# A change to a kernel

A Trainium2 kernel in raw Bass. Each change is traced through the code before it is run; then its result is given, and at the end why.

## The inputs

From the reference program:

~~~python
D_MODEL = 1024
BATCH = 1
SEQ = 1024
DEPTH = 1
GRID_W = 64
CTX_LEN = 256
D_MIX = D_MODEL
D_ATTN = D_MIX // 2
D_POOL = D_MIX - D_ATTN
MLA_HEADS = 4
QK_NOPE_DIM = 128
QK_ROPE_DIM = 64
QK_HEAD_DIM = QK_NOPE_DIM + QK_ROPE_DIM
V_HEAD_DIM = D_ATTN // MLA_HEADS
Q_LORA_RANK = 256
KV_LORA_RANK = 128
ROPE_AXIS_DIM = QK_ROPE_DIM // 2
ROPE_BASE = 10000.0
POOL_WINDOWS = (2, 4, 8, 16)
POOL_GROUPS = len(POOL_WINDOWS)
POOL_GROUP_DIM = D_POOL // POOL_GROUPS
Q_BLOCK = 128
NORM_EPS = 1e-6
OFF_CQ = 0
OFF_CKV = OFF_CQ + Q_LORA_RANK
OFF_KR = OFF_CKV + KV_LORA_RANK
OFF_GA = OFF_KR + QK_ROPE_DIM
OFF_PIN = OFF_GA + D_ATTN
OFF_GP = OFF_PIN + D_POOL
D_IN_PROJ = OFF_GP + D_POOL
DEPTH_2 = 2
N_EVEN = (DEPTH_2 + 1) // 2
N_ODD = DEPTH_2 // 2
CHUNK = 64
EPS = 1e-6
RET_HEADS = 4
RET_DV = D_MODEL // 2 // RET_HEADS
RET_DK = RET_DV
GLA_HEADS = 4
GLA_DV = D_MODEL // 2 // GLA_HEADS
GLA_DK = GLA_DV // 2
GLA_RANK = 16
GLA_TAU = 16.0
AB_IN = sum(AB_SIZES)
HGRN_DK = 128
def setup_inputs(seed=0):
    out = dict(first_inputs(seed))
    for name, value in second_inputs(seed + 1).items():
        if name != "x":
            out[name + "_2"] = value
    return out
def setup_inputs(seed=0):
    import zlib
    import numpy as np
    out = dict(_drawn_inputs(seed))
    spreads = {}
    factors = {'ctx': 6.634,
     'c_ctx': 3.5,
     'b_mod': 3.04,
     'q_lora_g': 8.0,
     'kv_lora_g': 6.098,
     'q_norm_g': 8.0,
     'k_norm_g': 8.0,
     'pool_scale': 2.733,
     'norm_mix_g_2': 2.807,
     'norm_ffn_g_2': 7.829,
     'final_norm_g_2': 8.098,
     'gla_b_a2_2': 3.723,
     'ret_norm_g_2': 21.721,
     'gla_norm_g_2': 8.0,
     'hgrn_lb_logits_2': 7.348,
     'hgrn_norm_g_2': 24.822}
    for name, (base, spread) in spreads.items():
        noise = np.random.default_rng([zlib.crc32(name.encode()), seed]).standard_normal(out[name].shape)
        drawn = base * np.exp(spread * noise) if base else spread * noise
        out[name] = __import__('jax').numpy.asarray(drawn.astype(out[name].dtype))
    for name, factor in factors.items():
        out[name] = (out[name] * factor).astype(out[name].dtype)
    return out
~~~

## The kernel

This version passes the check below. Parts that the changes do not touch are left out, as marked.

~~~python
import math
from contextlib import ExitStack, contextmanager
import numpy as np
import concourse.bass as bass
from concourse import mybir
P = 128
F32 = mybir.dt.float32
I32 = mybir.dt.int32
U32 = mybir.dt.uint32
ALU = mybir.AluOpType
ACT = mybir.ActivationFunctionType
AX = mybir.AxisListType
ds = bass.ds
D = 1024
T = 1024
CTX = 256
NT = T // P
NC_T = CTX // P
KD = D // P
# ... lines 20 to 23 left out
LR = LORA_Q + LORA_KV + ROPE
# ... lines 25 to 27 left out
D_FF = 2816
FF_T = D_FF // P
NE = 8
E_FF = 3584
EF_T = E_FF // P
UNIT = 512
WIDTHS = (192, 240, 248, 256, 264, 272, 288, 352, 512)
MAX_UNITS = (2 * T + NE * (UNIT - 1)) // UNIT
SLOTS = MAX_UNITS * UNIT
LEVELS = (64, 32, 16, 8, 4, 2, 1)
# ... lines 38 to 43 left out
def shape_constants():
# ... lines 45 to 49 left out
    row, col = np.repeat(np.arange(T // 64, dtype=f), 64), np.tile(np.arange(64, dtype=f), T // 64)
# ... lines 51 to 63 left out
    right = [np.concatenate([np.arange(b + s, b + 2 * s) for b in range(0, P, 2 * s)]) for s in LEVELS]
# ... lines 65 to 68 left out
def stage(nc, name, *sems):
    handles = [nc.alloc_semaphore(f"{name}_{s}") for s in sems]
    with nc.Block() as block:
        yield (block, *handles)
    nc.clear_and_free_semaphores(handles)
    nc.all_engine_barrier()
# ... lines 75 to 77 left out
    def at(self, off, *shape):
        n = math.prod(shape)
        ap = self.t[:, off:off + n]
        if len(shape) == 2:
            return ap.rearrange("p (a b) -> p a b", a=shape[0])
        if len(shape) == 3:
            return ap.rearrange("p (a b c) -> p a b c", a=shape[0], b=shape[1])
        return ap
# ... lines 86 to 89 left out
def credit(eng, sem, n):
    eng.nop().then_inc(sem, n)
# ... lines 92 to 148 left out
def project(nc, g, name, K, groups, w_src, nb, wbufs, evac, early=(), then=None, early_sem=0):
    early_by = [(b + early_sem, g.n_early[b + early_sem]) for b in early]
    G = len(groups)
# ... lines 152 to 154 left out
    with stage(nc, name, "w0", "w1", "mm", "ev0", "ev1") as (block, w0, w1, mm, ev0, ev1):
        landed, emptied = (w0, w1), (ev0, ev1)
# ... lines 157 to 221 left out
def blocks_of(w, c0, width):
    v = w.rearrange("(k p) n -> p k n", p=P)
    return lambda n: v[:, :, ds(c0 + n * width, width)] if not isinstance(n, int) else v[:, :, c0 + n * width:c0 + (n + 1) * width]
def front_stage(nc, g, I):
    A = g.arena
# ... lines 227 to 230 left out
    w0, w1, w_lr = A.at(8192, KD, 512), A.at(12288, KD, 512), A.at(12288, KD, LR)
# ... lines 232 to 245 left out
    W = T + PAD
    pt, s2, s4, inv = A.at(12288, 4, W), A.at(43584, W), A.at(44624, W), A.at(45664, T)
# ... lines 248 to 263 left out
        before = [min(FILL, n + n // 2) for n in (i, i + 1)]
# ... lines 265 to 269 left out
    with stage(nc, "front", *names) as (block, cvec, rest, x0, x1, x2, x3, x4, x5, x6, x7, x8, x9, m0, m1, m2, m3, m4, m5, m6, m7, m_gate, w_l, w_ga, w_gp, w_pin,
# ... lines 271 to 275 left out
        def _(sp):
# ... lines 277 to 305 left out
            for j in range(FILL):
                t, half = j % NT, j // NT
# ... lines 308 to 326 left out
        def _(pe):
# ... lines 328 to 376 left out
            def filler(j):
                t, half = j % NT, j // NT
# ... lines 379 to 468 left out
        def _(dve):
# ... lines 470 to 589 left out
            def branch(n):
# ... lines 591 to 594 left out
                to = g.br[:, :, 512 + f * P:512 + (f + 1) * P]
                V.tensor_tensor(to, to, g.ps[:, 2:4, :].rearrange("p a (t n) -> p (a t) n", n=P), ALU.mult).then_inc(y_taken, 1)
            for i, f in enumerate(F_ORDER):
# ... lines 598 to 601 left out
                while n < width:
                    to = bufs[step % 2]
# ... lines 604 to 616 left out
        def _(act):
# ... lines 618 to 634 left out
            def take_low_rank(t):
                act.wait_ge(lr_mm, t + 1)
                bank = g.ps[:, 6 + t % 2, :]
# ... lines 638 to 690 left out
def attention_stage(nc, g, I):
    A = g.arena
# ... lines 693 to 703 left out
    KEPT = NT - 2
# ... lines 705 to 713 left out
    with stage(nc, "attn", *names) as (block, w_in, x_in, sc, halved, neg, exped, tr_done, ev_done, pv, o_done, bt_tr, bt_taken, co_done, co_taken, xadded, root, xs_made, n_tr, n_taken, n_st, ht_in):
# ... lines 715 to 734 left out
        def _(pe):
# ... lines 736 to 755 left out
            def turn(p, a, i):
                u = 2 * p + a
                k0, k1 = pieces[i]
# ... lines 759 to 765 left out
            def values(p, a, i):
                h, u = 2 * (p % 2) + a, 2 * p + a
                k0, k1 = pieces[i]
# ... lines 769 to 857 left out
        def _(dve):
# ... lines 859 to 868 left out
            def take(p, a, i):
                u = 2 * p + a
                k0, k1 = pieces[i]
                dve.wait_ge(tr_done, 3 * u + i + 1)
                if u:
                    dve.wait_ge(pv, u)
                V.tensor_copy(pt[:, k0 * P:k1 * P], g.ps[:, 5, 0:(k1 - k0) * P]).then_inc(ev_done, 1)
# ... lines 876 to 887 left out
            def residual(t, n):
                dve.wait_ge(co_done, 2 * t + n + 1)
                half, own = slice(n * 512, (n + 1) * 512), g.br[:, t, n * 512:(n + 1) * 512]
# ... lines 891 to 900 left out
            def take_norm(t, i):
# ... lines 902 to 904 left out
                to = made[:, 4 * i:4 * i + 4, :] if t < KEPT else ht[:, 4 * i:4 * i + 4, t * P:(t + 1) * P]
# ... lines 906 to 942 left out
        def _(act):
# ... lines 944 to 951 left out
            def norm(t):
                act.wait_ge(xadded, 2 * t + 2)
                nc.scalar.activation(g.br[:, t, :], g.x[:, t, :], ACT.Square, accum_out=ss[:, t:t + 1])
                act.drain()
                nc.scalar.activation(sq[:, t:t + 1], ss[:, t:t + 1], ACT.Sqrt, scale=1.0 / D, bias=g.eps[:, 0:1]).then_inc(root, 1)
# ... lines 957 to 966 left out
def project_one_reader(nc, g, name, K, groups, w_src, nb, wbufs, evac, early=(), write_after=None):
    G, NB = len(groups), 8
    assert nb % 2 == 0 and G % NB == 0
    early_by = [(b, g.n_early[b]) for b in early]
    with stage(nc, name, "w0", "w1", "mm", "ev") as (block, w0, w1, mm, ev):
        landed = (w0, w1)
        @block.sync
        def _(sp):
            for b in range(2):
                if b in early:
                    credit(sp, landed[b], 16)
                else:
                    sp.dma_start(wbufs[b], w_src(b)).then_inc(landed[b], 16)
            if nb > 2:
                with sp.Fori(1, nb // 2) as i:
                    for b in range(2):
                        sp.wait_ge(mm, i * (2 * G) + (b - 1) * G)
                        sp.dma_start(wbufs[b], w_src(i * 2 + b)).then_inc(landed[b], 16)
        @block.tensor
        def _(pe):
            for b, n in early_by:
                pe.wait_ge(g.early[b], n)
            with pe.Fori(0, nb // 2) as i:
                for b in range(2):
                    pe.wait_ge(landed[b], i * 16 + 16)
                    for j in range(G):
                        pe.wait_ge(ev, i * (2 * G) + (b * G + j + 1))
                        for k in range(K):
                            lhsT, rhs, out = groups[j](wbufs[b], k, g.ps[:, j % NB, :])
                            last = nc.tensor.matmul(out, lhsT, rhs, start=(k == 0), stop=(k == K - 1))
                        last.then_inc(mm, 1)
        @block.vector
        def _(dve):
            credit(dve, ev, NB)
            if write_after is not None:
                dve.wait_ge(*write_after)
            with dve.Fori(0, nb // 2) as i:
# ... lines 1004 to 1014 left out
def ffn_stage(nc, g, I, xt):
    A = g.arena
    w_gate, w_up, w_down = (I[n].rearrange("a k n -> (a k) n") for n in ("ffn_w_gate_2", "ffn_w_up_2", "ffn_w_down_2"))
    wg, wu = blocks_of(w_gate, 0, P), blocks_of(w_up, 0, P)
# ... lines 1019 to 1034 stand in the diff
    def quarter(i, j):
        return down_rows[:, (i - 1) * K:i * K, (j - 1) * 512:j * 512]
    def hidden_of(i, j, t, k0=0, k1=K):
        t0 = (2 - i) * 512 + t * P
        return h[:, (j - 1) * K + k0:(j - 1) * K + k1, t0:t0 + P]
# ... lines 1040 to 1046 stand in the diff
        if m in (4, 5, 1):
            return high[:, k, :]
        return low[k // 4][:, k % 4, :]
    LS_BY, made = {}, 1
    for n in range(STEPS):
        if ORDER[n // 4] not in (4, 3):
            made += 1
# ... lines 1054 to 1061 stand in the diff
            def load(n, b):
                sp.dma_start(buf[b][:, :, 0:P], wg(n)).then_inc(landed[b], 16)
                sp.dma_start(buf[b][:, :, P:2 * P], wu(n)).then_inc(landed[b], 16)
            def load_piece(i, j, q):
                k0, k1 = PIECES[q]
                sp.dma_start(spare[:, 0:k1 - k0, :], quarter(i, j)[:, k0:k1, :]).then_inc(piece, 16)
# ... lines 1068 to 1085 stand in the diff
                load_piece(1, 2, q)
            sp.wait_ge(piece_used, 3)
            load_piece(1, 1, 0)
            sp.wait_ge(dn_done, 8)
            sp.dma_start(high, quarter(2, 2)).then_inc(b22, 16)
            sp.wait_ge(dn_done, 12)
            for q in range(3):
                load_low(1, 2, q, b12)
            sp.dma_start(dead, quarter(2, 1)).then_inc(b21_again, 16)
            for q in (1, 2):
                sp.wait_ge(piece_used, 3 + q)
                load_piece(1, 1, q)
            sp.wait_ge(piece_used, 6)
            load_piece(2, 2, 0)
            for q in (1, 2):
                sp.wait_ge(piece_used, 6 + q)
                load_piece(2, 2, q)
            sp.wait_ge(dn_done, 20)
            sp.wait_ge(piece_used, 9)
            for b in range(2):
                sp.dma_start(g.w[b], w_next(b)).then_inc(g.early[b], 16)
            for t in range(NT):
                sp.wait_ge(xadded, finished(t))
                sp.dma_start(g.x_dram[t * P:(t + 1) * P, :], g.x[:, t, :]).then_inc(g.moved[0], 16)
        @block.tensor
        def _(pe):
            def first_up(b):
                for a in range(2):
                    for k in range(KD):
                        last = nc.tensor.matmul(g.ps[:, 4 * b + 2 + a, :], g.first_up[b][:, k, a * P:(a + 1) * P], xt[:, k, 512:T], start=(k == 0), stop=(k == KD - 1))
                return last
            pe.wait_ge(g.begun, 4)
# ... lines 1118 to 1148 stand in the diff
                last.then_inc(dn_done, 1)
            def turn_norm(m):
                b = 4 + 2 * (m % 2)
                pe.wait_ge(xs_made, m + 1)
                if m >= 2:
                    pe.wait_ge(n_taken, m - 1)
                for k in range(KD):
                    last = nc.tensor.transpose(g.ps[:, b + k // 4, (k % 4) * P:(k % 4 + 1) * P], xs[m % 2][:, k * P:(k + 1) * P], g.ident)
                last.then_inc(n_tr, 1)
            for n in range(STEPS):
                down(n)
                if n >= 24:
                    for m in range(max(0, 2 * (n - 24) - 1), 2 * (n - 24) + 1):
                        turn_norm(m)
# ... lines 1163 to 1173 stand in the diff
                    act.wait_ge(n_tr, m - 1)
                nc.scalar.activation(xs[m % 2], g.x[:, t, :], ACT.Square, accum_out=ss[:, t:t + 1])
                act.drain()
                nc.scalar.activation(sq[:, t:t + 1], ss[:, t:t + 1], ACT.Sqrt, scale=1.0 / D, bias=g.eps[:, 0:1]).then_inc(root, 1)
# ... lines 1178 to 1188 stand in the diff
                if n >= 2 and n < 24:
# ... lines 1190 to 1196 stand in the diff
            def add(n):
# ... lines 1198 to 1203 stand in the diff
                last.then_inc(xadded, 1)
            def add_piece(i, q, to):
                k0, k1 = PIECES[q]
                dve.wait_ge(piece, 16 * (3 * i + q + 1))
                own = low[q] if to is low else to[:, k0:k1, :]
                V.tensor_tensor(own, own, spare[:, 0:k1 - k0, :], ALU.add).then_inc(piece_used, 1)
                if q == 2:
                    dve.drain().then_inc(combined, 1)
            def take_from_high(q):
                k0, k1 = PIECES[q]
                dve.wait_ge(b21, 16)
                dve.wait_ge(b11, 48)
                V.tensor_tensor(high[:, k0:k1, :], high[:, k0:k1, :], low[q], ALU.subtract)
                if q == 2:
                    dve.drain().then_inc(combined, 1)
            def take_from_low(q):
                k0, k1 = PIECES[q]
                dve.wait_ge(b22, 16)
                dve.wait_ge(b12, 48)
                V.tensor_tensor(low[q], low[q], high[:, k0:k1, :], ALU.subtract)
                if q == 2:
                    dve.drain().then_inc(combined, 1)
            def scaled(m):
                t = NORMS[m]
                dve.wait_ge(root, m + 1)
                V.reciprocal(rs[:, t:t + 1], sq[:, t:t + 1])
                dve.drain()
                V.tensor_scalar(xs[m % 2], g.x[:, t, :], rs[:, t:t + 1], None, ALU.mult).then_inc(xs_made, 1)
            def take_norm(m):
                b, t = 4 + 2 * (m % 2), NORMS[m]
# ... lines 1234 to 1252 stand in the diff
                if n + 2 < STEPS and ORDER[(n + 2) // 4] in LEFT:
                    sum_tokens(n + 2)
                if n == 1:
                    take_from_high(0)
# ... lines 1257 to 1268 left out
                if 18 <= n < 21:
                    if n == 18:
                        dve.wait_ge(b21_again, 16)
# ... lines 1272 to 1288 left out
def mixer_zero_stage(nc, g, I):
    A = g.arena
# ... lines 1291 to 1293 left out
    S = L + 2
# ... lines 1295 to 1318 left out
    gate = [A.at(47104 + 1024 * b, D) for b in range(2)]
# ... lines 1320 to 1348 left out
    names = ("consts", "pos_in", "w0", "w1", "wg0", "wg1", "wo0", "wo1", "mm", "v_taken", "ba_taken", "b_taken", "zed", "ln_made", "la_made",
# ... lines 1350 to 1352 left out
             "trk", "kd_made", "kdv", "o_done", "root", "og_made", "ot_tr", "ot_ready", "gg_done", "gate_made",
             "co_done", "xadded", "root1", "xs_made", "n1t", "ht_taken")
    with stage(nc, "m0", *names) as (block, consts, pos_in, w0, w1, wg0, wg1, wo0, wo1, mm, v_taken, ba_taken, b_taken, zed, ln_made, la_made,
                                     floated, pos_tr, angles, tables, rot_taken, rotated, turned, tr_taken,
                                     vout0, vout1, bout0, bout1, laout0, laout1, qout0, qout1, tout0, tout1, kout0, kout1, kout2,
                                     z_in0, z_in1, g_made, ekd, ek_exp, ek_made, e1, eq_made, diff, ex, ql_made, sc, picked,
                                     trk, kd_made, kdv, o_done, root, og_made, ot_tr, ot_ready, gg_done, gate_made,
                                     co_done, xadded, root1, xs_made, n1t, ht_taken):
        w_in, wg_in, wo_in, z_in = (w0, w1), (wg0, wg1), (wo0, wo1), (z_in0, z_in1)
# ... lines 1362 to 1367 stand in the diff
                    sp.wait_ge(b_out[b], 16 * 4)
                    sp.wait_ge(la_out[b], 16 * 2)
                sp.wait_ge(q_out[c % 2], 16 * (c // 2 + 1))
                sp.wait_ge(t_out[c % 2], 16 * (c // 2 + 1))
# ... lines 1372 to 1375 left out
            sp.dma_start(wba, blocks_of(w, 3584, 16)(0)).then_inc(consts, 16)
# ... lines 1377 to 1387 left out
            sp.dma_start(wb[0], blocks_of(w, 0, 512)(0)).then_inc(w_in[0], 16)
# ... lines 1389 to 1393 left out
            sp.dma_start(wb[1], blocks_of(w, 512, 512)(0)).then_inc(w_in[1], 16)
# ... lines 1395 to 1403 left out
            sp.dma_start(wg[0], blocks_of(w, 1536, 512)(0)).then_inc(wg_in[0], 16)
            sp.dma_start(wg[1], blocks_of(w, 3072, 512)(0)).then_inc(wg_in[1], 16)
            for s in range(24):
                if s == 8:
                    sp.wait_ge(mm, ROT + 8)
                    sp.dma_start(wb[0], blocks_of(w, 2560, 512)(0)).then_inc(w_in[0], 16)
                if s == 16:
                    sp.wait_ge(mm, BVAL)
                    sp.dma_start(wo[0], blocks_of(w_ab, 0, 512)(0)).then_inc(wo_in[0], 16)
# ... lines 1413 to 1418 left out
                elif 10 <= s < 18:
# ... lines 1420 to 1425 left out
                    load_chunk((s - 18) // 2)
            sp.wait_ge(mm, BVAL + 8)
            sp.dma_start(wo[1], blocks_of(w_ab, 0, 512)(1)).then_inc(wo_in[1], 16)
            for c in range(NT):
# ... lines 1430 to 1439 stand in the diff
                if p < 6:
                    pass
                elif p < 14:
                    pe.wait_ge(v_taken, p - 5)
                elif p < 16:
                    pe.wait_ge(ba_taken, p - 13)
                elif p < 24:
                    pe.wait_ge(b_taken, p - 15)
                elif p < 28:
                    pe.wait_ge(zed, p - 23)
                elif p < 44:
# ... lines 1451 to 1453 left out
                for k in range(K):
                    last = nc.tensor.matmul(g.ps[0:rows_out, p % 6, :], lhsT(k), rhs(k), start=(k == 0), stop=(k == K - 1))
# ... lines 1456 to 1465 left out
            def pair_free(n):
# ... lines 1467 to 1469 left out
                elif i == 3:
# ... lines 1471 to 1473 left out
            def scores(c, i):
# ... lines 1475 to 1480 left out
                elif i == 1:
# ... lines 1482 to 1506 left out
            def gates(c, i):
                n, k0 = i // 2, i % 2 * 4
                if k0 == 0:
                    pe.wait_ge(wg_in[n], 16)
                    if c >= 2:
                        pe.wait_ge(xadded, 2 * (c - 2) + n + 1)
# ... lines 1513 to 1516 left out
            def outputs(t, i):
                n, k0 = i // 2, i % 2 * 4
                if k0 == 0:
# ... lines 1520 to 1523 left out
                    else:
                        pe.wait_ge(xadded, 2 * (t - 1) + n + 1)
# ... lines 1526 to 1534 left out
            def turn_x(t):
                pe.wait_ge(xs_made, t + 1)
# ... lines 1537 to 1546 left out
            def out(c):
# ... lines 1548 to 1554 left out
                for h in range(H):
                    to = g.ps[:, 4, h * P:(h + 1) * P]
# ... lines 1557 to 1637 left out
        def _(dve):
# ... lines 1639 to 1695 left out
            def mid(c, s):
                left, _ = halves(G[c % 2], s)
                return left[:, :, :, s - 1:s].broadcast_to([P, F, P // (2 * s), s])
            def differences(c, m):
# ... lines 1700 to 1702 left out
                left, right = halves(e[lev % 2], s)
                V.tensor_tensor(left, mid(c, s), halves(G[c % 2], s)[0], ALU.subtract)
                V.tensor_tensor(right, halves(G[c % 2], s)[1], mid(c, s), ALU.subtract).then_inc(diff, 1)
            def queries(c, m):
                lev, s = level(c, m), LEVELS[m - 1]
                left, right = halves(e[lev % 2], s)
# ... lines 1709 to 1747 left out
            def update(c):
# ... lines 1749 to 1758 left out
                for f in range(F):
                    for u in range(2):
                        half, own = slice(64 * u, 64 * u + 64), slice(u * P, (u + 1) * P)
# ... lines 1762 to 1852 left out
        def _(act):
# ... lines 1854 to 1859 left out
            def take_turned(s):
                act.wait_ge(turned, s + 1)
                if s < 8:
                    if s >= 2:
                        act.wait_ge(q_out[s % 2], 16 * (s // 2))
                    nc.scalar.activation(qts[s % 2], g.ps[:, 6 + s % 2, :], ACT.Copy).then_inc(tr_taken, 1)
# ... lines 1866 to 1873 left out
            for h in range(2):
                act.wait_ge(mm, BA + h + 1)
                nc.scalar.activation(bat[0:16, h * 512:(h + 1) * 512], g.ps[0:16, (BA + h) % 6, :], ACT.Copy).then_inc(ba_taken, 1)
            for i in range(8):
# ... lines 1878 to 1880 left out
                nc.scalar.activation(bqs[i % 2], g.ps[:, (BQK + i) % 6, :], ACT.Copy, scale=64 ** -0.5 if i < 4 else 1.0).then_inc(b_taken, 1)
# ... lines 1882 to 1915 left out
            def squares_x(t):
                act.wait_ge(xadded, 2 * t + 2)
# ... lines 1918 to 1931 left out
            for c in range(NT + 2):
# ... lines 1933 to 1939 left out
                if before:
                    nc.scalar.activation(sq, ss, ACT.Sqrt, scale=1.0 / P, bias=g.eps[:, 0:1]).then_inc(root, 1)
                if last_but:
                    nc.scalar.activation(sq1, ss1, ACT.Sqrt, scale=1.0 / D, bias=g.eps[:, 0:1]).then_inc(root1, 1)
                if now:
# ... lines 1945 to 1948 left out
                    nc.scalar.activation(kd, g.ps[:, 2 * (turn_of(c, 3) % 2), 0:256].rearrange("p (f n) -> p f n", n=P), ACT.Copy).then_inc(kd_made, 1)
                    exps(c, 3)
                if before:
# ... lines 1952 to 1954 left out
                    nc.scalar.activation(ot[:, 0:4, :], g.ps[:, 4, :].rearrange("p (f n) -> p f n", n=P), ACT.Copy, scale=norm_r)
                    nc.scalar.activation(ot[:, 4:8, :], g.ps[:, 5, :].rearrange("p (f n) -> p f n", n=P), ACT.Copy, scale=norm_g).then_inc(ot_ready, 1)
                if now:
                    exps(c, 4)
                    exps(c, 5)
                    for n in range(2):
# ... lines 1961 to 1963 left out
                        nc.scalar.activation(gate[c % 2][:, n * 512:(n + 1) * 512], g.ps[:, 6 + n, :], ACT.Silu).then_inc(gate_made, 1)
# ... lines 1965 to 1968 left out
                    exps(c, 7)
                if c + 1 < NT:
                    exps(c + 1, 1)
def layer_zero(nc, g, I):
# ... lines 1973 to 1979 stand in the diff
    ffn_stage(nc, g, I, g.ht)
    for b in range(2):
        g.n_early[b] += 16
def project_scalar(nc, g, name, K, groups, w_src, wbuf, evac, early=None):
    early_by = g.n_early[early] if early is not None else 0
    with stage(nc, name, "w", "mm", "ev") as (block, landed, mm, ev):
        @block.sync
        def _(sp):
            if early is None:
                sp.dma_start(wbuf, w_src(0)).then_inc(landed, 16)
        @block.tensor
        def _(pe):
            if early is None:
                pe.wait_ge(landed, 16)
            else:
                pe.wait_ge(g.early[early], early_by)
            for j in range(len(groups)):
                if j >= 8:
                    pe.wait_ge(ev, j - 7)
                for k in range(K):
                    lhsT, rhs, out = groups[j](wbuf, k, g.ps[:, j % 8, :])
                    last = nc.tensor.matmul(out, lhsT, rhs, start=(k == 0), stop=(k == K - 1))
# ... lines 2002 to 2007 left out
def start_move(nc, moved, to, of):
    with nc.Block() as block:
        @block.sync
        def _(sp):
            sp.dma_start(to, of).then_inc(moved, 16)
def mixer_one_stage(nc, g, I):
    A = g.arena
# ... lines 2015 to 2017 left out
    S = L + 2
    ht, wb = A.at(16384, KD, T), [A.at(8192, KD, 512), A.at(12288, KD, 512)]
    wg = [A.at(0, KD, 512), A.at(4096, KD, 512)]
    wc = wb
    u1, y0, u2, lfo, lko = (A.at(35840 + 1024 * i, T) for i in range(5))
# ... lines 2023 to 2036 left out
    gate = [A.at(18432 + 1024 * b, D) for b in range(2)]
# ... lines 2038 to 2065 left out
    with stage(nc, "m1", *names) as (block, const_in, ht_out, wg0, wg1, w0, w1, wc0, wc1, mm, bound, bounds, ln1, y_made, f_taken, ln2, lf_made,
# ... lines 2067 to 2075 left out
        def _(sp):
# ... lines 2077 to 2082 left out
            for n in range(2):
                sp.dma_start(wg[n], blocks_of(w, 3 * D, 512)(n)).then_inc(wg_in[n], 16)
# ... lines 2085 to 2150 left out
        def _(pe):
# ... lines 2152 to 2227 left out
            def out(c):
# ... lines 2229 to 2236 left out
                for h in range(H):
                    to = g.ps[:, 4 + h // 4, (h % 4) * P:(h % 4 + 1) * P]
# ... lines 2239 to 2310 left out
        def _(dve):
            V = nc.vector
            def mid(t, c, s):
                left, _ = halves(t, s)
# ... lines 2315 to 2369 left out
            def normed(t):
# ... lines 2371 to 2373 left out
                for a in range(2):
                    half = slice(a * 512, (a + 1) * 512)
# ... lines 2376 to 2504 left out
        def _(act):
            def exps(c, m):
                lev, s = level(c, m), LEVELS[m - 1]
                act.wait_ge(diff, lev + 1)
                left = halves(kl[lev % 2], s)[0]
# ... lines 2510 to 2641 left out
    A = g.arena
# ... lines 2643 to 2647 left out
def router(nc, g, S, sems):
# ... lines 2649 to 2655 left out
    posf, col, block, w12 = S.at(720, C), S.at(736, C), S.at(752, C), S.at(768, NT, 2)
    Q, J = 2 * NE, len(WIDTHS)
# ... lines 2658 to 2660 left out
    past, ahead, row = S.at(968, J, Q), S.at(1112, Q, Q), S.at(1112, MAX_UNITS, Q)
# ... lines 2662 to 2751 left out
def expert_stage(nc, g, I, A, x, grow, out):
    NB_UP, NB_DN = E_FF // 256, D // P
    xg = A.at(0, 4, D)
    xt = A.at(4096, KD, UNIT)
    hid = A.at(8192, EF_T, UNIT)
# ... lines 2757 to 2760 left out
    sg = A.at(46080, 4, UNIT)
    idx = g.idx
    BLOCKS, J = UNIT // P, len(WIDTHS)
# ... lines 2764 to 2773 left out
    with stage(nc, "moe", *sems) as (block, *handles):
        route, (xg0, xg1, xg2, xg3, u0, u1, d0, d1, x_turned, xt_ready, up_done, silu, hidden, dn_done, yt_ready, y_turned, yg_ready, y_out, zeroed, places, begin, x_home, ye0, ye1, ye2, ye3, added, all_out, l0, l1, l2, l3, l4, l5, l6, l7, summed, root, ready, stored) = handles[:len(ROUTE)], handles[len(ROUTE):]
# ... lines 2776 to 2960 left out
        def _(pe):
# ... lines 2962 to 2980 left out
            def up(u, N):
                with pe.Fori(0, NB_UP // 2) as i:
                    pe.wait_ge(xt_ready, u * 4 + 4)
                    for b in range(2):
                        pe.wait_ge(up_in[b], u * (NB_UP // 2 * 32) + i * 32 + 32)
                        for f in range(2):
                            pe.wait_ge(hidden, u * EF_T + i * 4 + (2 * b + f + 1))
                            for a in range(2):
                                for k in range(KD):
                                    last = nc.tensor.matmul(g.ps[:, 2 * f + a, 0:N], wup[b][:, k, a * 256 + f * P:a * 256 + (f + 1) * P], xt[:, k, 0:N],
                                                            start=(k == 0), stop=(k == KD - 1))
                            last.then_inc(up_done, 1)
            def down(u, d, N):
# ... lines 2994 to 2997 left out
                for k in range(EF_T):
                    if d == 0 and k == EF_T - 2:
                        pe.wait_ge(hidden, u * EF_T + (EF_T + 2))
                    elif d == 0 and k == 0:
                        pe.wait_ge(hidden, u * EF_T + EF_T)
                    last = nc.tensor.matmul(g.ps[:, 4 + b, 0:N], wdn[b][:, k, :], hid[:, k, 0:N], start=(k == 0), stop=(k == EF_T - 1))
                last.then_inc(dn_done, 1)
# ... lines 3005 to 3035 left out
    A = g.arena
# ... lines 3037 to 3040 left out
def first_block(nc, g, I):
    A = g.arena
    g.qt, g.qr = A.at(16448, HEADS, T), A.at(20544, 2, T)
# ... lines 3044 to 3046 left out
    g.x, g.ht = A.at(0, NT, D), A.at(16384, KD, T)
# ... lines 3048 to 3055 left out
def program(nc, I, out):
    with ExitStack() as cx:
# ... lines 3058 to 3060 left out
        arena = sb("arena", 49600)
        g.arena = Arena(arena)
        psum = cx.enter_context(nc.psum_tensor("psum", [P, 8, 512], F32))
        g.ps = psum
# ... lines 3065 to 3079 left out
        g.begun_zero = nc.alloc_semaphore("begun_zero")
        g.begun = nc.alloc_semaphore("begun")
        g.early, g.n_early = [nc.alloc_semaphore(f"early{b}") for b in range(2)], [0, 0]
        g.moved = [nc.alloc_semaphore("moved_x_out")]
# ... lines 3084 to 3086 left out
        g.pos, g.gk = sb("pos", NT, 2, dt=U32)[:, :, :], sb("gk", NT, 2)[:, :, :]
        g.pos_last = sb("pos_last", NT, dt=U32)[:, :]
        g.top, g.top_i = sb("top", NT, 8)[:, :, :], sb("top_i", NT, 8, dt=U32)[:, :, :]
        g.ids, g.idx = sb("ids", UNIT // P * (MAX_UNITS + 1), dt=U32)[:, :], sb("idx", UNIT // P, dt=U32)[:, :]
        g.table, g.upto = sb("table", 1, MAX_UNITS, dt=I32)[:, :, :], sb("upto", len(WIDTHS) + 1, dt=I32)[:, :]
# ... lines 3092 to 3097 stand in the diff
        g.z_dram = nc.dram_tensor("z_dram", (NT, P, 3328), F32).ap()
        g.br_dram = nc.dram_tensor("br_dram", (T, D), F32).ap()
        g.h_dram = nc.dram_tensor("h_dram", (T, D), F32).ap()
        g.y_dram = nc.dram_tensor("y_dram", (SLOTS + 1, D), F32).ap()
# ... lines 3102 to 3105 left out
def kernel(**inputs):
# ... lines 3107 to 3109 left out
    arrays, I = {}, {}
# ... lines 3111 to 3113 left out
        I[name] = nc.dram_tensor(f"in_{name}", a.shape, mybir.dt.from_np(a.dtype), kind="ExternalInput").ap()
    out = nc.dram_tensor("out", (1, T, D), F32, kind="ExternalOutput").ap()
    program(nc, I, out)
    return run_bass_kernel_spmd(nc, [arrays], core_ids=[0]).results[0]["out"]
~~~

## The check

Each version is built for the chip and then run in the instruction-level simulator with its race detector on. The run must end, and the outputs must be finite and agree with the reference within bounds. A version can fail by a data race, a semaphore race, a deadlock, NaN or inf, wrong values, a read of memory that it has not written, or a refusal by the build. The simulator fills memory that was never written with NaN and refuses most reads of bytes that still belong to an earlier tile.

## Change 1, to the kernel above

~~~diff
--- before.py
+++ after.py
@@ -1019,16 +1019,23 @@
     w_next = blocks_of(I["c_w_in_2"].rearrange("a k n -> (a k) n"), D, 512)
     buf = [w.rearrange("p k n -> p (k n)")[:, 0:KD * 2 * P].rearrange("p (k n) -> p k n", k=KD) for w in g.w]
     h, tmp, ht = A.at(24576, FF_T, T), A.at(47104, 4, 512), A.at(16384, KD, T)
+    s1, s2, s4 = A.at(2048, 4, 512), A.at(0, 4, 512), A.at(4096, 4, 512)
+    a11, a12, a21, a22 = xt[:, 0:4, 0:512], xt[:, 4:8, 0:512], xt[:, 0:4, 512:T], xt[:, 4:8, 512:T]
+    s3 = a21
+    t1, t2, t4 = (A.at(6144 + 512 * i, 4, P) for i in range(3))
+    p1, u2, u3, g0 = (A.at(47104 + 512 * i, 512) for i in range(4))
+    u1, g1 = p1, u3
     xs = [A.at(47104, D), A.at(48128, D)]
     ss, sq, rs = (g.small.at(NT * i, NT) for i in range(3))
-    UP = 2 * FF_T
+    PAIRS = FF_T // 2 - 1
+    N = 2 * PAIRS
     K = FF_T // 2
     down_rows = w_down.rearrange("(k p) n -> p k n", p=P)
     PIECES = ((0, 4), (4, 8), (8, K))
     low = [A.at(10240, 4, 512), A.at(14336, 4, 512), A.at(8192, K - 8, 512)]
     high, spare = A.at(16384, K, 512), A.at(12288, 4, 512)
     dead = h[:, 0:K, 0:512]
-    sums = [(A.at(47104, 8, P), A.at(49152, K - 8, P)), (A.at(22016, 8, P), A.at(23040, K - 8, P))]
+    sums = [(xt[:, 6:8, 0:512].rearrange("p a (b t) -> p a b t", t=P), A.at(49152, K - 8, P)), (A.at(47104, 8, P), A.at(48128, K - 8, P))]
     ORDER = (2, 4, 6, 5, 3, 1, 7)
     STEPS, NB = 4 * len(ORDER), 4
     NORMS = (0, 1, 4, 2, 5, 3, 6, 7)
@@ -1040,7 +1047,11 @@
     def sum_of(n, k0, k1):
         if ORDER[n // 4] == 7:
             return hidden_of(1, 1, n % 4, k0, k1)
-        return sums[n % 2][0][:, k0:k1, :] if k1 <= 8 else sums[n % 2][1][:, k0 - 8:k1 - 8, :]
+        if k0 >= 8:
+            return sums[n % 2][1][:, k0 - 8:k1 - 8, :]
+        if n % 2:
+            return sums[1][0][:, k0:k1, :]
+        return sums[0][0] if (k0, k1) == (0, 8) else sums[0][0][:, k0 // 4, k0 % 4:k0 % 4 + 1, :]
     def weight_of(m, k):
         if m == 7:
             return dead[:, k, :]
@@ -1054,8 +1065,8 @@
             LS_BY[n] = made
     def finished(t):
         return 4 * ORDER.index(1) + 4 if t < 4 else 4 * ORDER.index(7) + t - 3
-    names = ("w0", "w1", "mm", "sg", "hv", "b11", "b21", "b22", "b12", "b21_again", "piece", "piece_used", "combined", "summed", "dn_done", "xadded", "root", "xs_made", "n_tr", "n_taken")
-    with stage(nc, "ffn", *names) as (block, w0, w1, mm, silu, hidden, b11, b21, b22, b12, b21_again, piece, piece_used, combined, summed, dn_done, xadded, root, xs_made, n_tr, n_taken):
+    names = ("w0", "w1", "mm", "sg", "hv", "s_made", "t_made", "pm", "p1_made", "g0_silu", "g1_silu", "taken", "hid", "x_low", "x_high", "b11", "b21", "b22", "b12", "b21_again", "piece", "piece_used", "combined", "summed", "dn_done", "xadded", "root", "xs_made", "n_tr", "n_taken")
+    with stage(nc, "ffn", *names) as (block, w0, w1, mm, silu, hidden, s_made, t_made, pm, p1_made, g0_silu, g1_silu, taken, hid, x_low, x_high, b11, b21, b22, b12, b21_again, piece, piece_used, combined, summed, dn_done, xadded, root, xs_made, n_tr, n_taken):
         landed = (w0, w1)
         @block.sync
         def _(sp):
@@ -1068,18 +1079,29 @@
             def load_low(i, j, q, sem):
                 k0, k1 = PIECES[q]
                 sp.dma_start(low[q], quarter(i, j)[:, k0:k1, :]).then_inc(sem, 16)
+            def fetch_x(t, sem):
+                sp.dma_start(g.x[:, t, :], g.x_dram[t * P:(t + 1) * P, :]).then_inc(sem, 16)
             for b in range(2):
-                credit(sp, landed[b], 32)
+                load(1 + b * K, b)
             load_low(1, 1, 0, b11)
             load_low(1, 1, 1, b11)
-            with sp.Fori(1, FF_T // 2) as i:
+            with sp.Fori(2, FF_T // 2) as i:
                 for b in range(2):
-                    sp.wait_ge(mm, i * 4 + (2 * b - 2))
-                    load(i * 2 + b, b)
-            sp.wait_ge(mm, UP - 2)
+                    sp.wait_ge(pm, i * 14 + (7 * b - 21))
+                    load(i + b * K, b)
+            sp.wait_ge(pm, 7 * (N - 1))
             load_low(1, 1, 2, b11)
-            sp.wait_ge(mm, UP)
+            sp.wait_ge(g.x_away, 16 * NT)
+            sp.wait_ge(pm, 7 * (N - 1) + 2)
+            for t in (0, 1):
+                fetch_x(t, x_low)
+            sp.wait_ge(pm, 7 * (N - 1) + 5)
+            for t in (2, 3):
+                fetch_x(t, x_low)
+            sp.wait_ge(pm, 7 * N)
             sp.dma_start(high, quarter(2, 1)).then_inc(b21, 16)
+            for t in range(4, NT):
+                fetch_x(t, x_high)
             load_piece(1, 2, 0)
             for q in (1, 2):
                 sp.wait_ge(piece_used, q)
@@ -1118,31 +1140,46 @@
             credit(pe, mm, 1)
             first_up(0).then_inc(mm, 2)
             first_up(1).then_inc(mm, 1)
+            def product(bank, left, right):
+                for k in range(4):
+                    last = nc.tensor.matmul(g.ps[:, bank, :], right[:, k, :], left[:, k, :], start=(k == 0), stop=(k == 3))
+                last.then_inc(pm, 1)
             with pe.Fori(1, FF_T // 2) as i:
                 for b in range(2):
-                    pe.wait_ge(landed[b], i * 32 + 32)
-                    for half in range(2):
-                        pe.wait_ge(hidden, i * 4 + (2 * b + half + 1))
-                        for a in range(2):
-                            for k in range(KD):
-                                last = nc.tensor.matmul(g.ps[:, 4 * b + 2 * half + a, :], buf[b][:, k, a * P:(a + 1) * P], xt[:, k, half * 512:(half + 1) * 512],
-                                                        start=(k == 0), stop=(k == KD - 1))
-                        last.then_inc(mm, 1)
+                    gate, rise = buf[b][:, :, 0:P], buf[b][:, :, P:2 * P]
+                    pe.wait_ge(landed[b], i * 32)
+                    pe.wait_ge(hidden, 2 * b + 2)
+                    pe.wait_ge(taken, i * 12 + (6 * b - 8))
+                    product(4 * b, a11, gate[:, 0:4, :])
+                    pe.wait_ge(taken, i * 12 + (6 * b - 7))
+                    pe.wait_ge(t_made, i * 4 + (2 * b - 3))
+                    product(4 * b + 1, s2, t2)
+                    pe.wait_ge(taken, i * 12 + (6 * b - 6))
+                    product(4 * b + 2, a12, gate[:, 4:8, :])
+                    product(4 * b + 3, s3, rise[:, 0:4, :])
+                    pe.wait_ge(p1_made, i * 2 + (b - 1))
+                    product(4 * b, s1, t1)
+                    pe.wait_ge(taken, i * 12 + (6 * b + 1))
+                    pe.wait_ge(t_made, i * 4 + (2 * b - 2))
+                    product(4 * b + 1, a22, t4)
+                    pe.wait_ge(taken, i * 12 + (6 * b + 2))
+                    product(4 * b + 2, s4, rise[:, 4:8, :])
             def down(n):
                 m, t = ORDER[n // 4], n % 4
                 if n == 0:
                     pe.wait_ge(b11, 48)
-                    pe.wait_ge(hidden, UP + 2)
                 elif m == 5 and t == 0:
                     pe.wait_ge(b22, 16)
                 elif t == 0:
                     pe.wait_ge(combined, (0, 4, 6, 3, 1, 7).index(m))
                 if n >= NB:
                     pe.wait_ge(xadded, n - NB + 1)
+                elif n == 0:
+                    pe.wait_ge(taken, 12 + 6 * (N - 1))
                 if m not in (4, 3):
                     pe.wait_ge(summed, LS_BY[n] - (n == 0))
                 for k in range(K):
-                    if n == 0 and k == 8:
+                    if n == 0 and k == K - 1:
                         pe.wait_ge(summed, LS_BY[n])
                     tokens = hidden_of(2, 2, t, k, k + 1) if m == 4 else hidden_of(1, 1, t, k, k + 1) if m == 3 else sum_of(n, k, k + 1)
                     last = nc.tensor.matmul(g.ps[:, n % NB, :], tokens.rearrange("p a t -> p (a t)"), weight_of(m, k), start=(k == 0), stop=(k == K - 1))
@@ -1163,11 +1200,19 @@
             turn_norm(NT - 1)
         @block.scalar
         def _(act):
-            with act.Fori(0, FF_T // 2) as i:
-                for j in range(4):
-                    act.wait_ge(mm, i * 4 + (j + 1))
-                    act.wait_ge(hidden, i * 4 + (j + 1))
-                    nc.scalar.activation(tmp[:, j, :], g.ps[:, 2 * j, :], ACT.Silu).then_inc(silu, 1)
+            for j in range(4):
+                act.wait_ge(mm, j + 1)
+                nc.scalar.activation(tmp[:, j, :], g.ps[:, 2 * j, :], ACT.Silu).then_inc(silu, 1)
+            act.wait_ge(hidden, 4)
+            with act.Fori(1, FF_T // 2) as i:
+                for b in range(2):
+                    act.wait_ge(pm, i * 14 + (7 * b - 13))
+                    act.wait_ge(hid, i * 4 + (2 * b - 3))
+                    nc.scalar.activation(p1, g.ps[:, 4 * b, :], ACT.Copy).then_inc(p1_made, 1)
+                    act.wait_ge(taken, i * 12 + (6 * b + 2))
+                    nc.scalar.activation(g0, g0, ACT.Silu).then_inc(g0_silu, 1)
+                    act.wait_ge(taken, i * 12 + (6 * b + 5))
+                    nc.scalar.activation(g1, g1, ACT.Silu).then_inc(g1_silu, 1)
             for m, t in enumerate(NORMS):
                 act.wait_ge(xadded, finished(t))
                 if m >= 2:
@@ -1178,11 +1223,52 @@
         @block.vector
         def _(dve):
             V = nc.vector
-            credit(dve, hidden, 4)
-            def up(i, j):
-                dve.wait_ge(silu, i * 4 + (j + 1))
-                row = h[:, ds(i * 2 + j // 2, 1), (j % 2) * 512:(j % 2 + 1) * 512] if not isinstance(i, int) else h[:, i * 2 + j // 2:i * 2 + j // 2 + 1, (j % 2) * 512:(j % 2 + 1) * 512]
-                V.tensor_tensor(row.rearrange("p a n -> p (a n)"), tmp[:, j, :], g.ps[:, 2 * j + 1, :], ALU.mult).then_inc(hidden, 1)
+            def up(j):
+                dve.wait_ge(silu, j + 1)
+                V.tensor_tensor(h[:, K * (j // 2), (j % 2) * 512:(j % 2 + 1) * 512], tmp[:, j, :], g.ps[:, 2 * j + 1, :], ALU.mult).then_inc(hidden, 1)
+            def weights_a(b):
+                V.tensor_tensor(t1, buf[b][:, 0:4, P:2 * P], buf[b][:, 0:4, 0:P], ALU.subtract)
+                dve.drain()
+                V.tensor_tensor(t2, buf[b][:, 4:8, P:2 * P], t1, ALU.subtract)
+                V.tensor_tensor(buf[b][:, 0:4, P:2 * P], buf[b][:, 4:8, P:2 * P], buf[b][:, 0:4, P:2 * P], ALU.subtract).then_inc(t_made, 1)
+            def weights_b(b):
+                dve.drain()
+                V.tensor_tensor(t4, buf[b][:, 4:8, 0:P], t2, ALU.subtract).then_inc(t_made, 1)
+            def take(i, b, then):
+                def bank(j):
+                    return g.ps[:, 4 * b + j, :]
+                def row(half):
+                    r = h[:, ds(i + b * K, 1), half * 512:(half + 1) * 512] if not isinstance(i, int) else h[:, i + b * K:i + b * K + 1, half * 512:(half + 1) * 512]
+                    return r.rearrange("p a n -> p (a n)")
+                dve.wait_ge(p1_made, i * 2 + (b - 1))
+                dve.wait_ge(pm, i * 14 + (7 * b - 12))
+                V.tensor_tensor(u2, p1, bank(1), ALU.add).then_inc(taken, 1)
+                dve.wait_ge(pm, i * 14 + (7 * b - 11))
+                V.tensor_tensor(g0, p1, bank(2), ALU.add).then_inc(taken, 1)
+                dve.drain()
+                dve.wait_ge(pm, i * 14 + (7 * b - 10))
+                V.tensor_tensor(u3, u2, bank(3), ALU.add).then_inc(taken, 1)
+                dve.drain()
+                dve.wait_ge(pm, i * 14 + (7 * b - 9))
+                V.tensor_tensor(u1, u3, bank(0), ALU.add)
+                V.tensor_tensor(u2, u2, bank(0), ALU.add).then_inc(taken, 1)
+                if then is not None:
+                    dve.wait_ge(landed[1 - b], i * 32 + 32 * b)
+                    weights_a(1 - b)
+                dve.wait_ge(pm, i * 14 + (7 * b - 8))
+                V.tensor_tensor(g1, u3, bank(1), ALU.add).then_inc(taken, 1)
+                if then is not None:
+                    weights_b(1 - b)
+                else:
+                    dve.drain()
+                    sum_tokens(0, ((0, 8), (8, K - 1)))
+                dve.wait_ge(g1_silu, i * 2 + (b - 1))
+                V.tensor_tensor(row(1), g1, u1, ALU.mult).then_inc(hid, 1)
+                dve.wait_ge(pm, i * 14 + (7 * b - 7))
+                V.tensor_tensor(u2, u2, bank(2), ALU.add).then_inc(taken, 1)
+                dve.drain()
+                dve.wait_ge(g0_silu, i * 2 + (b - 1))
+                V.tensor_tensor(row(0), g0, u2, ALU.mult).then_inc(hid, 1)
             LEFT = {2: ((2, 1), (2, 2), ALU.add), 6: ((2, 1), (1, 1), ALU.subtract), 5: ((1, 1), (1, 2), ALU.add), 1: ((1, 1), (2, 2), ALU.add), 7: ((1, 2), (2, 2), ALU.subtract)}
             def sum_tokens(n, parts=((0, 8), (8, K))):
                 m, t = ORDER[n // 4], n % 4
@@ -1190,7 +1276,10 @@
                     dve.wait_ge(dn_done, n - 1)
                 for k0, k1 in parts:
                     one, two, op = LEFT[m]
-                    last = V.tensor_tensor(sum_of(n, k0, k1), hidden_of(*one, t, k0, k1), hidden_of(*two, t, k0, k1), op)
+                    to, one, two = sum_of(n, k0, k1), hidden_of(*one, t, k0, k1), hidden_of(*two, t, k0, k1)
+                    if n % 2 == 0 and n < 24 and k0 == 0:
+                        one, two = (y.rearrange("p (a b) t -> p a b t", a=2) for y in (one, two))
+                    last = V.tensor_tensor(to, one, two, op)
                 last.then_inc(summed, 1)
             TO = {1: ((1, 1, ALU.add), (2, 2, ALU.add)), 2: ((2, 1, ALU.add), (2, 2, ALU.subtract)), 3: ((1, 2, ALU.add), (2, 2, ALU.add)), 4: ((1, 1, ALU.add), (2, 1, ALU.add)),
                   5: ((1, 1, ALU.subtract), (1, 2, ALU.add)), 6: ((2, 2, ALU.add),), 7: ((1, 1, ALU.add),)}
@@ -1198,6 +1287,9 @@
                 m, t = ORDER[n // 4], n % 4
                 dve.wait_ge(dn_done, n + 1)
                 dve.drain()
+                dve.wait_ge(x_low, 64)
+                if m != 2:
+                    dve.wait_ge(x_high, 64)
                 for i, j, op in TO[m]:
                     to = g.x[:, (2 - i) * 4 + t, (j - 1) * 512:j * 512]
                     last = V.tensor_tensor(to, to, g.ps[:, n % NB, :], op)
@@ -1234,19 +1326,31 @@
                 dve.wait_ge(n_tr, m + 1)
                 V.tensor_tensor(ht[:, :, t * P:(t + 1) * P], g.ps[:, b:b + 2, :].rearrange("p a (k t) -> p (a k) t", t=P),
                                 g.mix_g[:, 8:16].unsqueeze(2).broadcast_to([P, KD, P]), ALU.mult).then_inc(n_taken, 1)
-            with dve.Fori(0, FF_T // 2 - 1) as i:
-                for j in range(4):
-                    up(i, j)
-            last_pair = FF_T // 2 - 1
-            up(last_pair, 0)
-            up(last_pair, 1)
+            credit(dve, taken, 12)
+            credit(dve, hid, 2)
+            up(0)
+            dve.wait_ge(g.x_away, 16 * NT)
+            V.tensor_tensor(s1, a21, a22, ALU.add)
             dve.drain()
-            sum_tokens(0, ((0, 8),))
-            up(last_pair, 2)
-            up(last_pair, 3)
+            V.tensor_tensor(s2, s1, a11, ALU.subtract)
             dve.drain()
-            sum_tokens(0, ((8, K),))
-            dve.wait_ge(mm, UP)
+            V.tensor_tensor(s4, a12, s2, ALU.subtract)
+            dve.wait_ge(landed[0], 32)
+            weights_a(0)
+            weights_b(0)
+            up(1)
+            up(2)
+            dve.wait_ge(mm, 4)
+            V.tensor_tensor(s3, a11, a21, ALU.subtract).then_inc(s_made, 1)
+            up(3)
+            with dve.Fori(1, PAIRS) as i:
+                take(i, 0, True)
+                take(i, 1, True)
+            take(PAIRS, 0, True)
+            take(PAIRS, 1, None)
+            dve.drain()
+            sum_tokens(0, ((K - 1, K),))
+            dve.wait_ge(pm, 7 * N)
             sum_tokens(1)
             for n in range(STEPS):
                 add(n)
@@ -1362,6 +1466,9 @@
         v_out, b_out, la_out, q_out, t_out, k_out = (vout0, vout1), (bout0, bout1), (laout0, laout1), (qout0, qout1), (tout0, tout1), (kout0, kout1, kout2)
         @block.sync
         def _(sp):
+            def put_away(t):
+                sp.wait_ge(xadded, 2 * t + 2)
+                sp.dma_start(g.x_dram[t * P:(t + 1) * P, :], g.x[:, t, :]).then_inc(g.x_away, 16)
             def load_chunk(c):
                 sp.wait_ge(v_out[c % 2], 16 * (4 + c // 2 + 1))
                 for b in range(2):
@@ -1430,10 +1537,14 @@
                 if c + 2 < NT:
                     sp.wait_ge(o_done, c + 1)
                     load_chunk(c + 2)
+                if c >= 3:
+                    put_away(c - 3)
             sp.wait_ge(gg_done, 2 * NT)
             for b in range(2):
                 for i in range(2):
                     sp.dma_start(*g.next_weights(b, i)).then_inc(g.early[b], 16)
+            for t in range(NT - 3, NT):
+                put_away(t)
         @block.tensor
         def _(pe):
             def group(p, K, lhsT, rhs, rows_out=P, done=1):
@@ -1973,7 +2084,7 @@
     A = g.arena
     w_gate, w_up = I["ffn_w_gate_2"].rearrange("a k n -> (a k) n"), I["ffn_w_up_2"].rearrange("a k n -> (a k) n")
     g.first_up = [A.at(28672 + 2048 * b, KD, 2 * P) for b in range(2)]
-    g.next_weights = lambda b, i: (g.first_up[b][:, :, i * P:(i + 1) * P], blocks_of((w_gate, w_up)[i], 0, P)(b))
+    g.next_weights = lambda b, i: (g.first_up[b][:, :, i * P:(i + 1) * P], blocks_of((w_gate, w_up)[i], 0, P)(b * (FF_T // 2)))
     mixer_zero_stage(nc, g, I)
     for b in range(2):
         g.n_early[b] += 32
@@ -3092,6 +3203,7 @@
         g.zeros = sb("zeros", ZERO_W)[:, :]
         g.y_cleared = nc.alloc_semaphore("y_cleared")
         g.x_back = nc.alloc_semaphore("x_back")
+        g.x_away = nc.alloc_semaphore("x_away")
         g.x_dram = nc.dram_tensor("x_dram", (T, D), F32).ap()
         g.ht_dram, g.lf_dram, g.lk_dram, g.q_dram = (nc.dram_tensor(f"{n}_dram", (NT, P, KD, P), F32).ap() for n in ("ht", "lf", "lk", "q"))
         g.v_dram = nc.dram_tensor("v_dram", (T, D), F32).ap()
~~~

### Trace

1. The diff by hunk.
- Buffers: s1 at 2048, s2 at 0, s4 at 4096, t1/t2/t4 at 6144 to 7679 (all over g.x, 0 to 8191); s3 overwrites a21 of xt; p1/u2/u3/g0 at 47104 to 49151; `sums` moves into xt, 49152 and 47104.
- `sum_of` gets a 4-D form for even n.
- Names: ten new semaphores.
- Sync: real loads of blocks 1 and 12, Fori from 2, waits on pm, x fetched back.
- Tensor: seven 4-deep products per block, banks 4b to 4b+3.
- Scalar: four Silu, then p1, g0, g1.
- Vector: `up`, `weights_a/b`, `take`, split `sum_tokens`, `add` waits for x.
- mixer_zero: `put_away`; layer_zero: block index b*11; program: `x_away`.

2. Space. FF_T=22, K=11, PAIRS=10, N=20. h is 24576+22528=47104. p1, u2, u3, g0 end at 49152; the sums tail of K-8=3 tiles is 384, ending 49536, under 49600. sums[1] is 47104 to 48127 and 48128 to 48511. t4 ends at 7680. All fit.

3. Algebra. With A=[a11 a12; a21 a22] (rows are tokens, columns are k) and B=[gate; rise], b11=gate 0:4, b21=gate 4:8, b12=rise 0:4, b22=rise 4:8. s1=a21+a22, s2=s1-a11, s3=a11-a21, s4=a12-s2. t1=b12-b11, t2=b22-t1, t3=b22-b12, t4=b21-t2 in Winograd's sign-flipped form. The hunk does t1=rise0-gate0, t2=rise4-t1, rise0:=rise4-rise0 (t3), t4=gate4-t2. Then P1=a11b11, P2=s2t2, a12b21, s3t3, s1t1, a22t4, s4b22. g0=P1+a12b21 is c11, gate of low tokens. u2=P1+s2t2; u3=u2+s3t3; c21=u3+a22t4 (standard t4=t2-b21 is subtracted, so plus is right); c22=u3+s1t1; c12=u2+s1t1+s4b22. g1=u3+bank1 (second use, a22t4), u1=u3+bank0 = c22, u2+bank0+bank2 = c12. row(1)=g1*u1 and row(0)=g0*u2 are right.

4. The pm order per block: bank 0 (1), 1 (2), 2 (3), 3 (4), 0 again (5), 1 again (6), 2 again (7). At i=1, b=0, Scalar waits pm 14-13=1; Vector waits 2, 3, 4, 5, 6, 7. At b=1 the Scalar wait is 8. These match. At i=10, b=1 the last is 140+7-7=140=7N, matching.

5. The taken order: u2 1, g0 2, u3 3, u2 4, g1 5, final 6; credit 12. At i=1,b=0 Tensor waits taken 4, 5, 6 at first (credit 12 meets them). Bank 0 for the block at i=2,b=0 waits 24-8=16=12+4 (fourth taken of block i=1,b=0). Bank 1 waits 17, its fifth; bank 2 waits 18, its sixth. Bank 3's third take is covered. Inside a block, bank 0 again waits p1_made 1 at i=1,b=0; bank 1 again waits 12+1, bank 2 again 14. These match. Scalar's Silu of g0 waits 12+2=14, g1 waits 17: right.

6. Does one semaphore's credit race? `credit(dve, taken, 12)` is a nop on Vector and later increments come from Vector too, a single engine. `hid` credit 2 is the same. Each of the Fori waits on `taken` and `hid` then grows from trip to trip.

7. First products and buffers. What fills g.w for blocks 1 and 12? `load(1 + b*K, b)` issues at stage start; block 0 and 11 live in first_up at 28672 to 32767, inside h (24576 to 47103). h row r covers 24576+1024r, so first_up[0] is rows 4 and 5, first_up[1] rows 6 and 7. `up` writes rows 0 and 11 only. `take` first writes row 1 and 12 at i=1, row 4 at i=4. Pairs at i≥1 wait `hidden` 2 on Tensor, and row 4 arrives after mm 4. Closed. g.w was unused by first_up.

8. t weights: at i=1,b=0 Tensor waits t_made 1 then 2. weights_a(0) gives 1, weights_b(0) gives 2. At b=1 3 then 4, made in take(1,0,True). landed[1] wait: i*32+32*0=32, the first load. For b=1, next is buffer 0 of i+1: 32i+32. At i=1 64. Right. Tensor waits landed[b] i*32=32. Right: product of rise 0:4 waits earlier on t_made 1, which follows the t3 write in queue order on the same instruction's increment.

9. Is t1/t2/t4 overwritten while Tensor reads? weights_a for the next block is run after the wait pm for 5th (s1 t1 done; s2 t2 done), so t1 and t2 are free. weights_b writes t4 after pm 6, when a22 t4 is done. Good. t3 writes into the other buffer. weights_b's t4 reads t2 with a drain before. The sync reload of buf[b] waits pm i*14+7b-21: at i=2,b=0 7, all of block (1,0); at i=2,b=1 14. Vector reads of buf[0] (weights) precede t_made, which precedes pm. The reload happens for i=2 while weights for it wait landed 64. Good. Is rise 4:8 read by Tensor only after t3? Yes, unaltered.

10. In weights_a, t3 is written in place, out = rise 0:4, after t1 read the same bytes; t1's read precedes with a drain between. Good.

11. The u2/g0/p1 hazards. p1=u1. Scalar writes p1 for the next block after waiting hid i*4+2b-3: i=1,b=0 needs 1 (credit 2); i=1,b=1 needs 3, that is row(1) of the first block, which read u1. Good. At i=2,b=0 5: credit 2, four for i=1 gives 6; row(1) of (1,1) is 5. Good. u1 written over p1: Vector reads p1 for u2, g0 earlier; same engine, with drains. g1=u3: `V.tensor_tensor(g1, u3, bank(1))` in place elementwise. But u1 reads u3 earlier, in order. Vector reads of u1 in row(1): with then, weights_b's drain covers; else drain. Next block's u2 write follows row(0) reading u2, in order. g0 next write: row(0) reads g0 earlier. Scalar Silu in place on g0 is ordered by taken and g0_silu. u3 next write after row(1) read g1. u3 is read by u1 after drain. u2+bank2 reads u2 written before; drains sit between (weights_a's). In the None case `dve.drain()` in the else precedes. Good. Race detector: Silu g1 writes u3's bytes, after taken 5, and Vector waits g1_silu. Good.

12. tmp occupies 47104 to 49151, shared with p1 etc. Scalar p1 write at i=1 follows `act.wait_ge(hidden, 4)`. Vector u2 follows p1_made. Good.

13. s tiles. s1, s2, s4 and t lie in g.x, which mixer_zero stores out. `dve.wait_ge(g.x_away, 16 * NT)` precedes the s1 write: 8 stores of 16, 128. Is g.x read by the other readers? The stage's barrier ends them. Does x_dram have an earlier use: g.x is later stored through g.moved[0]; that store after `xadded` follows the fetch, ordered by x_low/x_high on Vector. s1 reads a21, a22 of xt; s2 after drain; s4 reads s2 after drain. t1 etc. need no drain on s. s3 overwrites a21=xt[:, 0:4, 512:T], waiting mm 4. The engine has read a21 in first_up by then, so that order closes.

14. Is s3 ready before Tensor reads it? Vector's order at the start: s1, s2, s4, weights_a(0) (t_made 1), weights_b(0) (t_made 2), up(1) (hidden 2), up(2), `dve.wait_ge(mm, 4)`, then `V.tensor_tensor(s3, a11, a21, ALU.subtract).then_inc(s_made, 1)`, then up(3). Tensor at i=1, b=0 waits landed[0] 32, hidden 2, taken 4, 5, 6 (met by the credit of 12) and t_made 1. It then issues `product(4 * b + 3, s3, rise[:, 0:4, :])`. hidden 2 comes from up(1), two Vector instructions before s3. t_made 1 is earlier still, and the wait for t_made 2 comes later and is also before s3. p1_made stands after the product. No printed wait on any engine names s_made; the Tensor hunk has its start, `credit(pe, mm, 1)`, and whole loop in the diff. So after hidden 2 Tensor may stream xt[:, 0:4, 512:T] while Vector is writing it, with only Silu 2 and up(2) between. The Trainium skill states that engines run in parallel and meet only through semaphores. The suspicion stands: a write by Vector and a read by Tensor on the same SBUF bytes, unordered.

15. The remaining places. x fetch of t=0,1 overwrites s2 (0 to 2047) after pm 7(N-1)+2, the s2 product; t=2,3 overwrites s1 after the fifth; the rest after pm 140. sums[0] sits at 22528 in a12, written after the last block's sixth product; `high` ends at 22016. `put_away` waits xadded 2t+2 with both halves; its last three come after the next-weight loads and need only Vector's progress, so no cycle shows. Operands of Vector in PSUM are at most one per instruction.

16. Forecast. The algebra, counts and reload waits agree, and no cycle or build refusal shows. The fault met first is the s3 product at i=1, b=0, whose read nothing orders against Vector's subtraction; a stale read would also make wrong values, but the race detector meets the unordered pair first.

Verdict before the run: it fails with a data race (chance of passing: 4 in 100).

### Result

The version failed with a data race.

~~~text
RaceCondition: Single-core race (core 0)
READ(arena) without proper synchronization with prior op WRITE(arena) which is DVE instruction #1229, but this READ is only synchronized with DVE instructions through #1227.
Prior Instruction I-8750 : DVE TensorTensor wait:S[ffn_mm]>=4 out=[dt.float32@arena_set+16896:[[49600, 128], [1024, 4], [1, 512]]] in=[dt.float32@arena_set+16384:[[49600, 128], [1024, 4], [1, 512]], dt.float32@arena_set+16896:[[49600, 128], [1024, 4], [1, 512]]] op=AluOpType.subtract  update:S[ffn_s_made]++1
Current Instruction I-8115 :  PE Matmult out=[dt.float32@psum_set+1536:[[4096, 128], [1, 512]]] in=[dt.float32@arena_set+16896:[[49600, 128], [1, 512]], dt.float32@arena_set+8320:[[49600, 128], [1, 128]]] start_tensor_calc=True stop_tensor_calc=False tile_size=(128, 128) tile_position=(0, 0) 
~~~

## Trying a fix

Step 14 found this. DVE #1229 is the subtraction into `s3` (arena 16896, the start of a21) that raises `ffn_s_made`; the PE read into psum 1536 is bank 3's product, synchronised only through #1227. Tensor must wait for `s_made` 1; one wait ahead of its loop covers every `s3` product.

~~~diff
--- before.py
+++ after.py
@@ -1141,4 +1141,5 @@
             first_up(0).then_inc(mm, 2)
             first_up(1).then_inc(mm, 1)
+            pe.wait_ge(s_made, 1)
             def product(bank, left, right):
                 for k in range(4):
~~~

The only increment of `s_made` belongs to the `s3` subtraction, so every later Tensor read follows that write. No cycle arises: Vector reaches it with x_away, landed[0], silu 3 and mm 4, and Tensor has already issued both `first_up` groups before the new wait. No space or other count changes. The remaining risk is a second fault in the many new counts or in the fetch of x that this race hid; the recount of banks and buffers shows none. Chance of passing: 90 in 100.

The patched version failed with a data race.

~~~text
RaceCondition: Single-core race (core 0)
WRITE(arena) without proper synchronization with prior op READ(arena) which is DVE instruction #1243, but this WRITE is only synchronized with DVE instructions through #1242.
Prior Instruction I-8814 : DVE TensorTensor out=[dt.float32@arena_set:R[DVE_tmp_8819][[49600, 128], [1, 512]]] in=[dt.float32@arena_set+48640:[[49600, 128], [1, 512]], dt.float32@arena_set+47616:[[49600, 128], [1, 512]]] op=AluOpType.mult  update:S[ffn_hid]++1
Current Instruction I-8825 : DVE TensorTensor wait:S[ffn_pm]>=R[DVE_tmp_8822] out=[dt.float32@arena_set+47616:[[49600, 128], [1, 512]]] in=[dt.float32@arena_set+47104:[[49600, 128], [1, 512]], dt.float32@psum_set+2560:[[4096, 128], [1, 512]]] op=AluOpType.add  update:S[ffn_taken]++1
~~~

### A second try, on top of the first

The first fault is gone: the message no longer names `s3`, and it shows another that it hid. The prior operation, DVE #1243, is the closing `V.tensor_tensor(row(0), g0, u2, ALU.mult)`, reading `g0` at 48640 and `u2` at 47616. The next `take` opens with `V.tensor_tensor(u2, p1, bank(1), ALU.add)`, which writes 47616 and is covered only through #1242, the last subtotal before the drain. Its waits do not help: `p1_made` follows a `hid` count that reaches only row(1), and `pm` 2 follows no later one. A drain must head `take`. The same slip stands in the block with `then` None: `u1` reads `u3`, and `g1` overwrites it with no drain, since `weights_a` is skipped. An `else` supplies that one.

~~~diff
--- before.py
+++ after.py
@@ -1242,4 +1242,5 @@
                     r = h[:, ds(i + b * K, 1), half * 512:(half + 1) * 512] if not isinstance(i, int) else h[:, i + b * K:i + b * K + 1, half * 512:(half + 1) * 512]
                     return r.rearrange("p a n -> p (a n)")
+                dve.drain()
                 dve.wait_ge(p1_made, i * 2 + (b - 1))
                 dve.wait_ge(pm, i * 14 + (7 * b - 12))
@@ -1257,4 +1258,6 @@
                     dve.wait_ge(landed[1 - b], i * 32 + 32 * b)
                     weights_a(1 - b)
+                else:
+                    dve.drain()
                 dve.wait_ge(pm, i * 14 + (7 * b - 8))
                 V.tensor_tensor(g1, u3, bank(1), ALU.add).then_inc(taken, 1)
~~~

The head drain orders row(0)'s reads of `g0` and `u2` before their next writes, across the loop edge too; the `else` drain orders `u1`'s read of `u3` before `g1`. Other rewrites inside `take` already have a drain between. Neither drain can block, as it waits only for issued Vector work, and no count or space changes. What remains is a hidden fault in the tail, where x is fetched back and the sums move into xt. Chance of passing: 82 in 100.

The patched version passed the check.

The pass confirms that `s_made` and the drain heading `take` cure the two reported races; it was not run on a chip. The "`pm` 2" of the second try is the block's second product; the failing write waits for `pm` 9. The need of the `else` drain is unproven. Given up is some overlap: early products wait for s3, and Vector empties before each `take`.

## Why change 1 failed

The first rule comes from the Trainium skill's architecture page: engines run in parallel, meet only through semaphores, and unsynchronised access to the same memory is a real hazard. Before the change nothing in this stage wrote over xt until its last up product had read it: the load into `high` and `sum_tokens(1)` both stood behind a wait for `mm` at `UP`. So Tensor's up products needed no such wait.

The second rule is the check's: a Vector instruction that, like the refused one in the message, writes without itself reading them bytes that an earlier Vector instruction reads needs that read covered by a drain or a wait; queue order alone did not satisfy it here. Before the change Vector only read `tmp` in the loop, Scalar rewrote it after a `hidden` wait, and a drain stood before the first sums.

For the first fault a chip would be exposed too: Tensor can read a21 before, or partly through, the subtraction, giving wrong products. How often is not run. Whether a chip needs the drain for the second is not shown.

The trace in hindsight. Step 14 decided the first result, and by the real cause. Step 11 missed the second: it closed "Next block's u2 write follows row(0) reading u2, in order" on queue order alone, and the run of the first try refused that write at i=1, between b=0 and b=1. The same step closed the next write of g0, and in the last block the write of g1 over the u3 that u1 reads, on queue order alone as well; the last patch puts a drain before each, though no message named either. The forecast of step 16 named only the s3 fault.

Step 15's "need only Vector's progress" rests on a guess: the lines of the mixer that increment `xadded` are left out. The patched version reached the end and agreed with the reference, so, that point of step 11 apart, the algebra of step 3, the `pm` and `taken` counts of steps 4 and 5, the reload waits of step 9 and the x fetches of step 15 hold in the simulator there.

To carry over. When a change overwrites an operand in place on one engine for another engine to read, find the wait that covers the writing instruction: on its increment, on that of a later compute instruction or drain on that queue, or through a chain of such waits. A semaphore that is incremented but waited on nowhere in the printed code deserves a search first. Then check each reused scratch tile on a single engine too: for this check, "in order" is not enough between a read and the next write, so look for a drain, or a wait that covers the read, across block and loop edges.
